# A change to a kernel

A Trainium2 kernel in Tile for eight cores. Each change is traced through the code before it is run; then its result is given, and at the end why.

## The inputs

From the reference program:

~~~python
D_MODEL = 2048
BATCH = 1
SEQ = 256
DEPTH = 2
HEAD_DIM = 128
N_HEADS_TOTAL = D_MODEL // HEAD_DIM
N_HEADS_C = N_HEADS_TOTAL // 4
N_HEADS_A = (N_HEADS_TOTAL - N_HEADS_C) // 2
N_HEADS_B = N_HEADS_TOTAL - N_HEADS_C - N_HEADS_A
DIFF_QK_DIM = HEAD_DIM // 2
WIDTH_A = N_HEADS_A * HEAD_DIM
WIDTH_B = N_HEADS_B * HEAD_DIM
WIDTH_C = N_HEADS_C * HEAD_DIM
MIX_WIDTH = WIDTH_A + WIDTH_B + WIDTH_C
IN_COLS = 3 * WIDTH_A + 3 * WIDTH_B + 2 * WIDTH_C
DILATION_PATTERNS = ((128, 1), (512, 4), (2048, 16))
BLK = 128
CHUNK = 128
ROPE_THETA = 500000.0
ROPE_FRACTION = 4
FFN_DIM = 5632
CONV_WIDTH = 3
EPS = 1e-6
kernel_name = "hybrid_dilated_diff_sgu_convffn"
_first_inputs = setup_float32
_narrow_inputs = setup_float32
~~~

The reference program's inputs, by name, type and shape, before any split over the cores:

~~~text
x: bfloat16 [1, 256, 2048]
norm_mix: bfloat16 [2, 2048]
w_in: bfloat16 [2, 2048, 5632]
lambda_q1: bfloat16 [2, 64]
lambda_k1: bfloat16 [2, 64]
lambda_q2: bfloat16 [2, 64]
lambda_k2: bfloat16 [2, 64]
diff_subln: bfloat16 [2, 128]
sgu_ln_g: bfloat16 [2, 512]
sgu_ln_b: bfloat16 [2, 512]
sgu_w: bfloat16 [2, 4, 128, 128]
sgu_b: bfloat16 [2, 4, 128]
w_out: bfloat16 [2, 2048, 2048]
norm_ffn: bfloat16 [2, 2048]
w_up: bfloat16 [2, 2048, 11264]
conv_w: bfloat16 [2, 3, 11264]
conv_b: bfloat16 [2, 11264]
w_down: bfloat16 [2, 5632, 2048]
norm_final: bfloat16 [2048]
~~~

## The kernel

This version passes the check below.

~~~python
import math
import numpy as np
import concourse.bass as bass
from concourse import mybir
ALU = mybir.AluOpType
AF = mybir.ActivationFunctionType
AX = mybir.AxisListType
BF = mybir.dt.bfloat16
F32 = mybir.dt.float32
P = 128
NC = 8
D = 2048
S = 256
KT = D // P
FSH = 704
UPW = 1472
FFN = 5632
EPS = 1e-6
NEG = -1e30
ALL = ("core_a", "core_b", "hbm")
def input_shard_spec():
    return {
        "w_out": (None, None, ALL),
        "w_down": (None, ALL, None),
        "norm_ffn": (None, ALL),
        "norm_final": (ALL,),
    }
def _tables():
    def rope(head_dim):
        rd = head_dim // 4
        inv = 1.0 / (500000.0 ** (np.arange(0, rd, 2, dtype=np.float64) / rd))
        ang = np.arange(S, dtype=np.float64)[:, None] * inv[None, :]
        return np.cos(ang).T, np.sin(ang).T
    cos = np.ones((2, P, S), np.float32)
    sin = np.zeros((2, P, S), np.float32)
    perm = np.zeros((2, P, P), np.float32)
    for kind, hd, starts in ((0, 128, (0,)), (1, 64, (0, 64))):
        c, s = rope(hd)
        n = c.shape[0]
        for st in starts:
            cos[kind, st : st + n] = c
            cos[kind, st + n : st + 2 * n] = c
            sin[kind, st : st + n] = s
            sin[kind, st + n : st + 2 * n] = s
            for i in range(n):
                perm[kind, st + n + i, st + i] = -1.0
                perm[kind, st + i, st + n + i] = 1.0
    q = np.arange(S)[:, None]
    k = np.arange(S)[None, :]
    d = q - k
    cnt = ((d >= 0) & (d <= 128)).astype(np.float64)
    cnt += (d >= 0) & (d % 4 == 0) & (d // 4 <= 128)
    cnt += (d >= 0) & (d % 16 == 0) & (d // 16 <= 128)
    full = np.full((2, S, S), NEG, np.float64)
    full[0][cnt > 0] = np.log(cnt[cnt > 0])
    full[1][d >= 0] = 0.0
    mask = -np.concatenate([full[:, :P, :P], full[:, P:, :]], axis=2)
    flags = np.zeros((NC, P, 8), np.float32)
    for r in range(NC):
        if r < 3:
            flags[r, :, 0] = -(128.0**-0.5)
        elif r < 6:
            flags[r, :64, 0] = -(64.0**-0.5)
            flags[r, 64:, 1] = -(64.0**-0.5)
            flags[r, :, 2] = 1.0
        else:
            flags[r, :, 4] = 1.0
        flags[r, :, 3] = 1.0 - flags[r, :, 2]
        flags[r, :, 6] = 128.0**0.5 * flags[r, :, 2]
        flags[r, :, 5] = 1.0 - flags[r, :, 4]
    kinds = [0, 0, 0, 1, 1, 1, 1, 1]
    trig = np.concatenate([cos, sin, perm], axis=2)[kinds]
    return trig.astype(np.float32), mask[kinds].astype(np.float32), flags
def kernel(tc, ins, outs):
    import ml_dtypes
    nc = tc.nc
    V, A, G, T, SY = nc.vector, nc.scalar, nc.gpsimd, nc.tensor, nc.sync
    trig_np, mask_np, flags_np = _tables()
    bf_np = ml_dtypes.bfloat16
    d_trig = nc.inline_tensor(trig_np.astype(bf_np), name="ctrig")
    d_mask = nc.inline_tensor(mask_np, name="cmask")
    d_flag = nc.inline_tensor(flags_np, name="cflag")
    d_id = nc.inline_tensor(np.eye(P, dtype=np.float32).astype(bf_np), name="cid")
    d_tri = nc.inline_tensor(np.triu(np.ones((P, P), np.float32)), name="ctri")
    out = outs[0]
    lam_init = [0.8 - 0.6 * math.exp(-0.3 * l) for l in range(2)]
    ps_ = SY.partition_id()
    pa_ = A.partition_id()
    pg_ = G.partition_id()
    with (
        tc.tile_pool(name="wts", bufs=1) as wts,
        tc.tile_pool(name="cst", bufs=1) as cst,
        tc.tile_pool(name="net", bufs=1) as net,
        tc.tile_pool(name="act", bufs=2) as act,
        tc.tile_pool(name="pacc", bufs=3, space=bass.MemoryType.PSUM) as pacc,
        tc.tile_pool(name="psc", bufs=1, space=bass.MemoryType.PSUM) as psc,
        tc.tile_pool(name="pmi", bufs=3, space=bass.MemoryType.PSUM) as pmi,
    ):
        xtt = wts.tile([P, 2, D], BF, tag="wup", name="xtt")
        xt = [xtt[:, h] for h in range(2)]
        for h in range(2):
            SY.dma_start(out=xt[h], in_=ins["x"][0, h * P : (h + 1) * P, :])
        ident = cst.tile([P, P], BF, name="ident")
        A.dma_start(out=ident[:], in_=d_id[:, :])
        g0r = cst.tile([16, P], BF, name="g0r")
        A.dma_start(out=g0r[:], in_=ins["norm_mix"][0].rearrange("(k p) -> k p", p=P))
        trig = cst.tile([P, 2 * S + P], BF, name="trig")
        A.dma_start(out=trig[:], in_=d_trig[bass.ds(pa_, 1)].rearrange("a p c -> (a p) c"))
        flag = cst.tile([P, 8], F32, name="flag")
        A.dma_start(out=flag[:], in_=d_flag[bass.ds(pa_, 1)].rearrange("a p c -> (a p) c"))
        xo = cst.tile([P, 2, 256], BF, name="xo")
        A.dma_start(out=xo[:], in_=ins["x"][0].rearrange("(h p) c -> p h c", p=P)[:, :, bass.ds(pa_ * 256, 256)])
        mask = cst.tile([P, 3 * P], F32, name="mask")
        A.dma_start(out=mask[:], in_=d_mask[bass.ds(pa_, 1)].rearrange("a p c -> (a p) c"))
        tri = cst.tile([P, P], F32, name="tri")
        G.dma_start(out=tri[:], in_=d_tri[:, :])
        w_in = [[None] * 3 for _ in range(2)]
        w_out, w_up, w_dn = [None] * 2, [None] * 2, [None] * 2
        qoff = ps_ * 256 + (ps_ // 3) * 1536
        koff = qoff + 768 - (ps_ // 6) * 768
        voff = qoff + 1536 - (ps_ // 6) * 1024
        why = "the core index is in range(8)"
        qoff, koff, voff = (
            nc.s_assert_within(SY.snap(v), 0, 5632 - 256, skip_runtime_bounds_check_because=why) for v in (qoff, koff, voff)
        )
        bulk = []
        def after(d, *others):
            for o in others:
                tc.add_manual_dep(
                    d.ins, o.ins.name,
                    mybir.DependencyInfo(mybir.DependencyClass.Sync, mybir.DependencyReason.DATA),
                    reason="bound the bulk loads in flight",
                )
        def pull(out, in_, gate=None):
            d = SY.dma_start(out=out, in_=in_)
            if len(bulk) >= 3 + 6:
                after(d, bulk[-3])
            if gate is not None:
                after(d, gate)
            bulk.append(d)
        def load_in(l):
            for j, off in ((2, voff), (0, qoff), (1, koff)):
                t = wts.tile([P, KT, 256], BF, name=f"win{j}")
                src = ins["w_in"][l].rearrange("(k p) c -> p k c", p=P)
                for c in range(2):
                    pull(out=t[:, c * 8 : c * 8 + 8, :], in_=src[:, c * 8 : c * 8 + 8, bass.ds(off, 256)])
                w_in[l][j] = t
        def load_out(l):
            t = wts.tile([P, KT, 256], BF, name="wout")
            for c in range(2):
                pull(out=t[:, c * 8 : c * 8 + 8], in_=ins["w_out"][l].rearrange("(k p) c -> p k c", p=P)[:, c * 8 : c * 8 + 8])
            w_out[l] = t
        def load_up(l, lo, hi, gate=None, extra=()):
            if lo == 0:
                w_up[l] = wts.tile([P, KT, UPW], BF, tag="wup", name="wup")
            t = w_up[l]
            src = ins["w_up"][l].rearrange("(k p) c -> p k c", p=P)
            extra = list(extra)
            for i in range(lo, hi):
                c, g = i // 2, i % 2
                pull(
                    out=t[:, 2 * c : 2 * c + 2, g * 768 : g * 768 + FSH],
                    in_=src[:, 2 * c : 2 * c + 2, bass.ds(ps_ * FSH + g * FFN, FSH)],
                    gate=gate if i == lo else None,
                )
                if extra:
                    extra.pop(0)()
        def fold_up(l):
            t = w_up[l]
            for c in range(2):
                G.tensor_copy(out=t[:, 8 * c : 8 * c + 8, FSH : FSH + 64], in_=t[:, 8 * c : 8 * c + 8, UPW - 64 : UPW])
        wdn = wts.tile([P, 6, D], BF, name="wdn")
        G.memset(wdn[64:128, 5, :], 0.0)
        def load_dn(l, gate=None):
            for k in range(5):
                pull(out=wdn[:, k, :], in_=ins["w_down"][l][k * P : (k + 1) * P, :], gate=gate if k == 0 else None)
            pull(out=wdn[0:64, 5, :], in_=ins["w_down"][l][640:704, :])
        load_in(0)
        CV = 0
        rows1 = cst.tile([32, P], BF, name="rows1")
        G.memset(rows1[:], 0.0)
        rows = cst.tile([P, P], BF, name="rows")
        G.memset(rows[:], 0.0)
        lamr = cst.tile([P, 4, 2, 64], BF, name="lamr")
        sgw = cst.tile([P, 2, 2, P], BF, name="sgw")
        sgb = cst.tile([1, 2, 2, P], BF, name="sgb")
        coff = (pg_ // 7) * 2
        for l in range(2):
            G.dma_start(out=sgw[:, l], in_=ins["sgu_w"][l][bass.ds(coff, 2)].rearrange("g i j -> i g j"))
        G.dma_start(out=sgb[:], in_=ins["sgu_b"][:, bass.ds(coff, 2), :].unsqueeze(0))
        G.dma_start(out=rows1[0:2, :], in_=ins["diff_subln"][:, :])
        G.dma_start(out=rows1[2:6, :], in_=ins["sgu_ln_g"][:, bass.ds(coff * 128, 256)].rearrange("l (m p) -> l m p", p=P))
        G.dma_start(out=rows1[6:10, :], in_=ins["sgu_ln_b"][:, bass.ds(coff * 128, 256)].rearrange("l (m p) -> l m p", p=P))
        for i, n in enumerate(("lambda_q1", "lambda_k1", "lambda_q2", "lambda_k2")):
            G.dma_start(out=lamr[:, i], in_=ins[n][:, :].unsqueeze(0).broadcast_to([P, 2, 64]))
        small = []
        def srow(out, in_):
            small.append(lambda: SY.dma_start(out=out, in_=in_))
        srow(rows[88:92, :], ins["norm_ffn"].rearrange("l (m p) -> l m p", p=P))
        srow(rows[92:94, :], ins["norm_mix"][1][bass.ds(ps_ * 256, 256)].rearrange("(m p) -> m p", p=P))
        srow(rows[94:96, :], ins["norm_final"][:].rearrange("(m p) -> m p", p=P))
        for g in range(2):
            o = ps_ * FSH + g * FFN
            srow(rows[CV + 40 * g : CV + 40 * g + 30, :], ins["conv_w"][:, :, bass.ds(o, 640)].rearrange("l k (t p) -> (l k) t p", p=P))
            srow(rows[CV + 40 * g + 30 : CV + 40 * g + 40, :], ins["conv_b"][:, bass.ds(o, 640)].rearrange("l (t p) -> l t p", p=P))
            srow(rows[CV + 80 : CV + 86, 64 * g : 64 * g + 64], ins["conv_w"][:, :, bass.ds(o + 640, 64)].rearrange("l k p -> (l k) p"))
            srow(rows[CV + 86 : CV + 88, 64 * g : 64 * g + 64], ins["conv_b"][:, bass.ds(o + 640, 64)])
        def ccol(l, j, t):
            if t == 5:
                return CV + (80 + l * 3 + j if j < 3 else 86 + l)
            g, t = (0, t) if t < 5 else (1, t - 6)
            return CV + 40 * g + ((l * 3 + j) * 5 + t if j < 3 else 30 + l * 5 + t)
        load_out(0)
        ones = cst.tile([P, P], F32, name="ones")
        V.memset(ones[:], 1.0)
        onesb = cst.tile([P, P], BF, name="onesb")
        V.memset(onesb[:], 1.0)
        mhalf = cst.tile([P, 2], F32, name="mhalf")
        V.memset(mhalf[:], -0.5)
        gxf = [net.tile([P, NC * 258], BF, name=f"gx0{h}") for h in range(2)]
        gxa = [t[:, 0 : NC * 256].rearrange("p (r a f) -> p r a f", r=NC, a=2) for t in gxf]
        gxb = [net.tile([P, NC, 2, P], BF, name=f"gx1{h}")[:] for h in range(2)]
        gx = [[gxa, gxb]] * 2
        sq = [[[net.tile([P, NC, 1], F32, name=f"sq{l}{j}{h}") for h in range(2)] for j in range(2)] for l in range(2)]
        fin = [t[:].rearrange("p (r f) -> p r f", r=NC) for t in gxf]
        mixall = [[net.tile([P, NC, 2, P], BF, name=f"mx{h}") for h in range(2)]] * 2
        stat = [[net.tile([P, NC, 2], F32, name=f"st{l}{h}") for h in range(2)] for l in range(2)]
        rso = mixall
        rsi = [[net.tile([P, 16, P], BF, name=f"rsi{h}") for h in range(2)]] * 2
        outsb = [t[:] for t in gxf] + gxb + [t[:] for a in sq for b in a for t in b]
        outsb += [t[:] for t in mixall[0]] + [t[:] for a in stat for t in a]
        with tc.collective(
            replica_groups=[list(range(8))],
            shared_outs=outsb,
            sems=40,
        ) as cc:
            nsem = [0]
            def gather(dst, src):
                s = cc.sems[nsem[0]]
                nsem[0] += 1
                pat = "R p f -> S p R f" if len(src.shape) == 2 else "R p a f -> S p R a f"
                inc = cc.remote_dma_broadcast_einops(dst, src, remote_sem=s, repeat=pat)
                cc.wait_inc(s, inc, acquire=[dst])
            def rscatter(dst, src):
                s = cc.sems[nsem[0]]
                nsem[0] += 1
                inc = cc.remote_dma_broadcast_einops(dst, src, remote_sem=s, rearrange="R p S f -> S p R f")
                cc.wait_inc(s, inc, acquire=[dst])
            g0p = pmi.tile([P, 16], BF, name="mi")
            T.transpose(g0p[:], g0r[:], ident[0:16, 0:16])
            g0 = cst.tile([P, 16], F32, name="g0")
            V.tensor_copy(out=g0[:], in_=g0p[:])
            gx0 = [gx[0][0][h].rearrange("p r a f -> p (r a) f") for h in range(2)]
            xs = [cst.tile([P, 2, P], F32, name=f"xs{h}") for h in range(2)]
            ssq0 = [cst.tile([P, 1], F32, name=f"ssq0{h}") for h in range(2)]
            for h in range(2):
                A.activation(rsi[0][h][:].rearrange("p c f -> p (c f)"), xt[h], AF.Square, scale=D**-0.5, accum_out=ssq0[h][:])
                for c in range(4):
                    tp = pmi.tile([P, 4, P], BF, name="mi")
                    for i in range(4):
                        k = c * 4 + i
                        T.transpose(tp[:, i], xt[h][:, k * P : (k + 1) * P], ident[:])
                    V.tensor_tensor(out=gx0[h][:, c * 4 : c * 4 + 4], in0=tp[:], in1=g0[:, c * 4 : c * 4 + 4].unsqueeze(2).broadcast_to([P, 4, P]), op=ALU.mult)
            def own_x():
                for h in range(2):
                    tp = pmi.tile([P, 2, P], BF, name="mi")
                    for i in range(2):
                        T.transpose(tp[:, i], xo[:, h, i * P : (i + 1) * P], ident[:])
                    V.tensor_copy(out=xs[h][:], in_=tp[:])
            cols = cst.tile([P, P], F32, name="cols")
            cols1 = cst.tile([P, 32], F32, name="cols1")
            nlam = cst.tile([P, 2], F32, name="nlam")
            geff = cst.tile([P, 2], F32, name="geff")
            lng = cst.tile([P, 2, 2], F32, name="lng")
            wmT = [cst.tile([P, 2, P], BF, name=f"wmT{l}") for l in range(2)]
            BT = [cst.tile([P, 2, P], F32, name=f"BT{l}") for l in range(2)]
            def setup_cols():
                cp = pmi.tile([P, P], BF, name="mi")
                T.transpose(cp[:], rows[:], ident[:])
                V.tensor_copy(out=cols[:], in_=cp[:])
                V.tensor_scalar(out=cols[:, CV + 40 : CV + 80], in0=cols[:, CV + 40 : CV + 80], scalar1=0.5, scalar2=None, op0=ALU.mult)
                V.tensor_scalar(out=cols[64:128, CV + 80 : CV + 88], in0=cols[64:128, CV + 80 : CV + 88], scalar1=0.5, scalar2=None, op0=ALU.mult)
            def setup_lam():
                cp = pmi.tile([P, 32], BF, name="mi")
                T.transpose(cp[:], rows1[:], ident[0:32, 0:32])
                V.tensor_copy(out=cols1[:], in_=cp[:])
                lp = cst.tile([P, 2, 2, 64], F32, name="lp")
                V.tensor_tensor(out=lp[:], in0=lamr[:, 0::2], in1=lamr[:, 1::2], op=ALU.mult)
                ls = cst.tile([P, 2, 2], F32, name="ls")
                V.tensor_reduce(out=ls[:], in_=lp[:], axis=AX.X, op=ALU.add)
                le = cst.tile([P, 2, 2], F32, name="le")
                A.activation(le[:], ls[:], AF.Exp)
                for l in range(2):
                    V.tensor_sub(out=nlam[:, l : l + 1], in0=le[:, 1, l : l + 1], in1=le[:, 0, l : l + 1])
                    V.tensor_scalar(out=nlam[:, l : l + 1], in0=nlam[:, l : l + 1], scalar1=-lam_init[l], scalar2=flag[:, 2:3], op0=ALU.add, op1=ALU.mult)
                    V.tensor_scalar(out=geff[:, l : l + 1], in0=cols1[:, l : 1 + l], scalar1=1.0 - lam_init[l], scalar2=flag[:, 2:3], op0=ALU.mult, op1=ALU.mult)
                    V.tensor_scalar(out=geff[:, l : l + 1], in0=geff[:, l : l + 1], scalar1=flag[:, 3:4], scalar2=flag[:, 5:6], op0=ALU.add, op1=ALU.mult)
                    V.tensor_scalar(out=lng[:, l], in0=cols1[:, 2 + 2 * l : 4 + 2 * l], scalar1=flag[:, 4:5], scalar2=None, op0=ALU.mult)
            def setup_sgu(l):
                wp_ = pmi.tile([P, 2, P], BF, name="mi")
                for s in range(2):
                    T.transpose(wp_[:, s], sgw[:, l, s], ident[:])
                V.tensor_tensor(out=wmT[l][:], in0=wp_[:], in1=tri[:].unsqueeze(1).broadcast_to([P, 2, P]), op=ALU.mult)
                ra = pmi.tile([P, 2, 2, P], F32, name="mi")
                T.matmul(ra[:, 0], onesb[:], wmT[l][:], start=True, stop=True)
                T.matmul(ra[:, 1], onesb[0:1, :], sgb[:, l], start=True, stop=True)
                rb = cst.tile([P, 2, P], F32, name="rb")
                for s in range(2):
                    V.tensor_scalar(out=rb[:, s], in0=ra[:, 0, s], scalar1=cols1[:, 6 + 2 * l + s : 7 + 2 * l + s], scalar2=None, op0=ALU.mult)
                V.tensor_tensor(out=rb[:], in0=rb[:], in1=ra[:, 1], op=ALU.add)
                V.tensor_scalar(out=BT[l][:], in0=rb[:], scalar1=flag[:, 4:5], scalar2=None, op0=ALU.mult)
            def rsqrt(out, x, eps):
                if eps is not None:
                    G.tensor_scalar(out=out, in0=x, scalar1=eps, scalar2=None, op0=ALU.add)
                    x = out
                G.tensor_tensor(out=out, in0=x, in1=mhalf[:, 0 : x.shape[1]], op=ALU.pow)
            def rstd_of(ms, eps=EPS):
                r = act.tile([P, 1], F32, name="rr", bufs=4)
                rsqrt(r[:], ms, eps)
                return r
            def bcast(r):
                dg = act.tile([P, P], F32, name="dg")
                V.tensor_scalar(out=dg[:], in0=ident[:], scalar1=r[:], scalar2=None, op0=ALU.mult)
                pr = pmi.tile([P, P], F32, name="mi")
                T.matmul(pr[:], ones[:], dg[:], start=True, stop=True)
                R = act.tile([P, P], F32, name="R", bufs=4)
                V.tensor_copy(out=R[:], in_=pr[:])
                return R
            def rstd_from(sqt):
                tot = act.tile([P, 1], F32, name="tot")
                V.tensor_reduce(out=tot[:], in_=sqt.rearrange("p r o -> p o r"), axis=AX.X, op=ALU.add)
                return rstd_of(tot[:], None)
            kT = [cst.tile([P, 2, S], BF, name="kT")] * 2
            vS = [cst.tile([P, 2, 256], BF, name="vS")] * 2
            ub = [cst.tile([P, 11, S + 2], BF, name=f"ub{l}") for l in range(1)] * 2
            V.memset(ub[0][:, :, 0:2], 0.0)
            hb = [cst.tile([P, 6, P], BF, name=f"hb{h}") for h in range(2)]
            for h in range(2):
                V.memset(hb[h][64:128, 5], 0.0)
            def sumsq(h):
                x2 = act.tile([P, 2, P], BF, name="x2")
                A.activation(x2[:], xs[h][:], AF.Square)
                pq = pmi.tile([P, 1], F32, name="mi")
                for m in range(2):
                    T.matmul(pq[:], x2[:, m], onesb[:, 0:1], start=(m == 0), stop=(m == 1))
                return pq
            def scaled(h, gcol):
                g = act.tile([P, 2, P], BF, name="gxs")
                for m in range(2):
                    V.tensor_scalar(out=g[:, m], in0=xs[h][:, m], scalar1=cols[:, gcol + m : gcol + m + 1], scalar2=None, op0=ALU.mult)
                return g
            def send_x(h, gcol, dst, dsq):
                g = scaled(h, gcol)
                gather(dst, g[:])
                pq = sumsq(h)
                sqs = act.tile([P, 1], F32, name="sqs")
                V.tensor_scalar(out=sqs[:], in0=pq[:], scalar1=1.0 / D, scalar2=EPS / NC, op0=ALU.mult, op1=ALU.add)
                gather(dsq[:], sqs[:])
            def xk(l, j, h, k):
                return gx[l][j][h][:, k // 2, k % 2]
            class Mixer:
                def __init__(m, l, h):
                    m.l, m.h = l, h
                    m.nk = (h + 1) * P
                    m.hs = slice(h * P, (h + 1) * P)
                def pre(m):
                    l, h = m.l, m.h
                    m.r = rstd_of(ssq0[h][:]) if l == 0 else rstd_from(sq[l][0][h][:])
                    m.R = bcast(m.r)
                    m.cr = act.tile([P, 2, P], BF, name="cr")
                    V.tensor_tensor(out=m.cr[:, 0], in0=trig[:, h * P : (h + 1) * P], in1=m.R[:], op=ALU.mult)
                    V.tensor_tensor(out=m.cr[:, 1], in0=trig[:, S + h * P : S + (h + 1) * P], in1=m.R[:], op=ALU.mult)
                def pv_(m):
                    m.vac = pacc.tile([P, 256], F32, name="acc")
                    for k in range(KT):
                        T.matmul(m.vac[:], xk(m.l, 0, m.h, k), w_in[m.l][2][:, k, :], start=(k == 0), stop=(k == KT - 1))
                def ev(m):
                    m.gv = act.tile([P, 256], F32, name="gv")
                    st = act.tile([P, 2], F32, name="stl")
                    A.activation(m.gv[:], m.vac[:], AF.Gelu, scale=m.r[:], accum_out=st[:, 0:1])
                    gj = act.tile([P, 256], BF, name="gj")
                    A.activation(gj[:], m.gv[:], AF.Square, scale=512.0**-0.5, accum_out=st[:, 1:2])
                    gather(stat[m.l][m.h][:], st[:])
                    A.activation(vS[m.l][:, m.h], m.vac[:], AF.Copy, scale=m.r[:])
                def pq_(m, c0=0, c1=4):
                    if c0 == 0:
                        m.acc = pacc.tile([P, 4, P], F32, name="acc")
                    for c in range(c0, c1):
                        for k in range(KT):
                            T.matmul(m.acc[:, c], w_in[m.l][c // 2][:, k, (c % 2) * P : (c % 2 + 1) * P], xk(m.l, 0, m.h, k), start=(k == 0), stop=(k == KT - 1))
                def eu(m):
                    m.uR = act.tile([P, 2, P], BF, name="uR")
                    V.tensor_tensor(out=m.uR[:], in0=m.acc[:, 0:2], in1=m.R[:].unsqueeze(1).broadcast_to([P, 2, P]), op=ALU.mult)
                def gelu_u(m):
                    m.gu = act.tile([P, 2, P], BF, name="gu")
                    A.activation(m.gu[:], m.uR[:], AF.Gelu)
                def rot(m):
                    l = m.l
                    raw = act.tile([P, 4, P], BF, name="raw")
                    m.gate = A.activation(raw[:], m.acc[:], AF.Copy)
                    rot = pmi.tile([P, 4, P], F32, name="mi")
                    T.matmul(rot[:], trig[:, 2 * S :], raw[:], start=True, stop=True)
                    t1 = act.tile([P, 4, P], BF, name="t1")
                    V.tensor_tensor(out=t1[:], in0=raw[:], in1=m.cr[:, 0:1].broadcast_to([P, 4, P]), op=ALU.mult)
                    t2 = act.tile([P, 4, P], BF, name="t2", bufs=1)
                    V.tensor_tensor(out=t2[:], in0=rot[:], in1=m.cr[:, 1:2].broadcast_to([P, 4, P]), op=ALU.mult)
                    qr = act.tile([P, 2, P], BF, name="qr")
                    V.tensor_tensor(out=qr[:], in0=t1[:, 0:2], in1=t2[:, 0:2], op=ALU.add)
                    m.qm = act.tile([P, 2, 2, P], BF, name="qm")
                    A.activation(m.qm[:, 0], qr[:], AF.Copy, scale=flag[:, 0:1])
                    V.tensor_tensor(out=kT[l][:, :, m.hs], in0=t1[:, 2:4], in1=t2[:, 2:4], op=ALU.add)
                    V.tensor_scalar(out=m.qm[:, 1], in0=qr[:], scalar1=flag[:, 1:2], scalar2=None, op0=ALU.mult)
                def sc(m):
                    nk, l = m.nk, m.l
                    mk = mask[:, 0:P] if m.h == 0 else mask[:, P:]
                    mx = act.tile([P, 4], F32, name="mx")
                    m.E = act.tile([P, 2, 2, S], BF, name="E", bufs=1)
                    m.sl = act.tile([P, 4], F32, name="sl")
                    m.dg = act.tile([P, 4, P], BF, name="pdg")
                    scs = []
                    for s in range(2):
                        sc = psc.tile([P, 2, S], F32, name=f"sc{s}")
                        for j in range(2):
                            T.matmul(sc[:, j, 0:nk], m.qm[:, j, s], kT[l][:, s, 0:nk], start=True, stop=True)
                        scs.append(sc)
                    for s in range(2):
                        sm = act.tile([P, 2, S], F32, name="sm")
                        for j in range(2):
                            i = 2 * s + j
                            V.tensor_tensor_reduce(
                                out=sm[:, j, 0:nk], in0=scs[s][:, j, 0:nk], in1=mk, scale=1.0, scalar=3.0e38,
                                op0=ALU.add, op1=ALU.min, accum_out=mx[:, i : i + 1],
                            )
                            A.activation(m.E[:, s, j, 0:nk], sm[:, j, 0:nk], AF.Exp, scale=-1.0, bias=mx[:, i : i + 1], accum_out=m.sl[:, i : i + 1])
                def tr(m):
                    h, l = m.h, m.l
                    rl = act.tile([P, 4], F32, name="rl")
                    tp = pmi.tile([P, 2, 2, P], F32, name="mi")
                    pT = act.tile([P, 2, 2, P], BF, name="pT")
                    m.pT = pT
                    for s in range(2):
                        V.reciprocal(out=rl[:, 2 * s : 2 * s + 2], in_=m.sl[:, 2 * s : 2 * s + 2])
                        A.activation(m.dg[:, 2 * s], ident[:], AF.Copy, scale=rl[:, 2 * s : 2 * s + 1])
                        V.tensor_scalar(out=m.dg[:, 2 * s + 1], in0=ident[:], scalar1=rl[:, 2 * s + 1 : 2 * s + 2], scalar2=nlam[:, l : l + 1], op0=ALU.mult, op1=ALU.mult)
                        for kb in range(h + 1):
                            for j in range(2):
                                T.matmul(tp[:, s, kb], m.E[:, s, j, kb * P : (kb + 1) * P], m.dg[:, 2 * s + j], start=(j == 0), stop=(j == 1))
                    A.activation(pT[:, 0, 0 : h + 1], tp[:, 0, 0 : h + 1], AF.Copy)
                    V.tensor_copy(out=pT[:, 1, 0 : h + 1], in_=tp[:, 1, 0 : h + 1])
                def pv(m):
                    h, l = m.h, m.l
                    o = pmi.tile([P, 2, P], F32, name="mi")
                    for s in range(2):
                        for kb in range(h + 1):
                            T.matmul(o[:, s], m.pT[:, s, kb], vS[l][:, kb, s * P : (s + 1) * P], start=(kb == 0), stop=(kb == h))
                    os_ = act.tile([P, 2], F32, name="os")
                    oj = act.tile([P, 2, P], BF, name="oj")
                    for s in range(2):
                        A.activation(oj[:, s], o[:, s], AF.Square, accum_out=os_[:, s : s + 1])
                    orr = act.tile([P, 2], F32, name="orr")
                    rsqrt(orr[:], os_[:], P * EPS)
                    V.tensor_scalar(out=orr[:], in0=orr[:], scalar1=flag[:, 6:7], scalar2=flag[:, 3:4], op0=ALU.mult, op1=ALU.add)
                    m.on = act.tile([P, 2, P], BF, name="on")
                    V.tensor_scalar(out=m.on[:, 0], in0=o[:, 0], scalar1=orr[:, 0:1], scalar2=None, op0=ALU.mult)
                    A.activation(m.on[:, 1], o[:, 1], AF.Copy, scale=orr[:, 1:2])
                def ln(m):
                    l, h = m.l, m.h
                    st = stat[l][h]
                    ms = act.tile([P, 4], F32, name="ms")
                    V.tensor_tensor(out=ms[:, 0:2], in0=st[:, 6], in1=st[:, 7], op=ALU.add)
                    V.tensor_scalar(out=ms[:, 2:3], in0=ms[:, 0:1], scalar1=-1.0 / 512, scalar2=None, op0=ALU.mult)
                    V.scalar_tensor_tensor(out=ms[:, 3:4], in0=ms[:, 2:3], scalar=ms[:, 2:3], in1=ms[:, 1:2], op0=ALU.mult, op1=ALU.subtract)
                    V.tensor_scalar(out=ms[:, 3:4], in0=ms[:, 3:4], scalar1=-1.0, scalar2=0.0, op0=ALU.mult, op1=ALU.max)
                    vr = act.tile([P, 1], F32, name="vr")
                    rsqrt(vr[:], ms[:, 3:4], EPS)
                    m.vh = act.tile([P, 256], BF, name="vh")
                    V.tensor_scalar(out=m.vh[:], in0=m.gv[:], scalar1=ms[:, 2:3], scalar2=vr[:], op0=ALU.add, op1=ALU.mult)
                def y(m):
                    l = m.l
                    yp = pmi.tile([P, 2, P], F32, name="mi")
                    for s in range(2):
                        T.matmul(yp[:, s], m.vh[:, s * P : (s + 1) * P], wmT[l][:, s], start=True, stop=True)
                    m.yc = act.tile([P, 2, P], F32, name="yc")
                    for s in range(2):
                        V.scalar_tensor_tensor(out=m.yc[:, s], in0=yp[:, s], scalar=lng[:, l, s : s + 1], in1=BT[l][:, s], op0=ALU.mult, op1=ALU.add)
                def yu(m):
                    V.tensor_tensor(out=m.yc[:], in0=m.yc[:], in1=m.gu[:], op=ALU.mult)
                def join(m):
                    op_ = pmi.tile([P, 2, P], BF, name="mi")
                    for s in range(2):
                        T.transpose(op_[:, s], m.on[:, s], ident[:])
                    mx_ = act.tile([P, 2, P], BF, name="mix")
                    V.scalar_tensor_tensor(out=mx_[:], in0=op_[:], scalar=geff[:, m.l : m.l + 1], in1=m.yc[:], op0=ALU.mult, op1=ALU.add)
                    gather(mixall[m.l][m.h][:], mx_[:])
            def outproj(l, h):
                acc = pacc.tile([P, 2, P], F32, name="acc")
                for m in range(2):
                    for k in range(KT):
                        T.matmul(acc[:, m], w_out[l][:, k, m * P : (m + 1) * P], mixall[l][h][:, k // 2, k % 2], start=(k == 0), stop=(k == KT - 1))
                V.tensor_tensor(out=xs[h][:], in0=xs[h][:], in1=acc[:], op=ALU.add)
                send_x(h, 88 + 2 * l, gx[l][1][h], sq[l][1][h])
            GROUPS = [[0, 1, 6, 7], [2, 3, 8, 9], [4, 10, 5]]
            class Ffn:
                def __init__(m, l, h):
                    m.l, m.h = l, h
                def pre(m):
                    m.R = bcast(rstd_from(sq[m.l][1][m.h][:]))
                def group(m, gi):
                    l, h = m.l, m.h
                    u, R, lo = ub[l], m.R, h * P
                    grp = GROUPS[gi]
                    n = len(grp)
                    acc = pacc.tile([P, 4, P], F32, name="acc")
                    for i, t in enumerate(grp):
                        for k in range(KT):
                            o = t * P if t < 6 else 768 + (t - 6) * P
                            w = w_up[l][:, k, o : o + P]
                            T.matmul(acc[:, i], w, xk(l, 1, h, k), start=(k == 0), stop=(k == KT - 1))
                    c = act.tile([P, 4, P], BF, name="cc")
                    m1 = act.tile([P, 4, P], BF, name="m1")
                    if n == 4:
                        for i, t in ((0, grp[0]), (2, grp[2])):
                            m.gate = V.tensor_tensor(out=u[:, t : t + 2, 2 + lo : 2 + lo + P], in0=acc[:, i : i + 2], in1=R[:].unsqueeze(1).broadcast_to([P, 2, P]), op=ALU.mult)
                    else:
                        for i, t in enumerate(grp):
                            V.tensor_tensor(out=u[:, t, 2 + lo : 2 + lo + P], in0=acc[:, i], in1=R[:], op=ALU.mult)
                    for i, t in enumerate(grp):
                        w = lambda j: cols[:, ccol(l, j, t) : ccol(l, j, t) + 1]
                        A.activation(c[:, i], u[:, t, lo + 2 : lo + 2 + P], AF.Identity, bias=w(3), scale=w(2))
                        A.activation(m1[:, i], u[:, t, lo + 1 : lo + 1 + P], AF.Copy, scale=w(1))
                        V.scalar_tensor_tensor(out=c[:, i], in0=u[:, t, lo : lo + P], scalar=w(0), in1=c[:, i], op0=ALU.mult, op1=ALU.add)
                    V.tensor_tensor(out=c[:, 0:n], in0=c[:, 0:n], in1=m1[:, 0:n], op=ALU.add)
                    th = act.tile([P, 2, P], BF, name="th")
                    gsl = c[:, 0:2] if n == 4 else c[:, 0:3:2]
                    A.activation(th[:], gsl, AF.Tanh, scale=0.5)
                    V.scalar_tensor_tensor(out=th[:], in0=th[:], scalar=1.0, in1=gsl, op0=ALU.add, op1=ALU.mult)
                    if n == 4:
                        V.tensor_tensor(out=hb[h][:, grp[0] : grp[0] + 2], in0=th[:], in1=c[:, 2:4], op=ALU.mult)
                    else:
                        V.tensor_tensor(out=hb[h][:, 4], in0=th[:, 0], in1=c[:, 1], op=ALU.mult)
                        V.tensor_tensor(out=hb[h][0:64, 5], in0=th[0:64, 1], in1=c[64:128, 2], op=ALU.mult)
            def down(l, h):
                for q in range(4):
                    acc = pacc.tile([P, 4, P], F32, name="acc")
                    for i in range(4):
                        ct = q * 4 + i
                        for k in range(6):
                            T.matmul(acc[:, i], wdn[:, k, ct * P : (ct + 1) * P], hb[h][:, k], start=(k == 0), stop=(k == 5))
                    if q % 2 == 0:
                        A.activation(rsi[l][h][:, q * 4 : q * 4 + 4], acc[:], AF.Copy)
                    else:
                        V.tensor_copy(out=rsi[l][h][:, q * 4 : q * 4 + 4], in_=acc[:])
                rscatter(rso[l][h][:].rearrange("p r m f -> p r (m f)"), rsi[l][h][:].rearrange("p (s m) f -> p s (m f)", m=2))
            def sum_send(l, h):
                sm = pacc.tile([P, 2, P], F32, name="acc")
                for r in range(NC):
                    T.matmul(sm[:].rearrange("p m f -> p (m f)"), ident[:], rso[l][h][:, r].rearrange("p m f -> p (m f)"), start=(r == 0), stop=(r == NC - 1))
                V.tensor_tensor(out=xs[h][:], in0=xs[h][:], in1=sm[:], op=ALU.add)
                if l == 0:
                    send_x(h, 92, gx[1][0][h], sq[1][0][h])
                else:
                    final_send(h)
            def final_send(h):
                g = scaled(h, 94)
                pq = sumsq(h)
                fp = pmi.tile([P, 2, P], BF, name="mi")
                for m in range(2):
                    T.transpose(fp[:, m], g[:, m], ident[:])
                fs = act.tile([P, 129], F32, name="fs")
                V.tensor_scalar(out=fs[:, 128:129], in0=pq[:], scalar1=1.0 / D, scalar2=EPS / NC, op0=ALU.mult, op1=ALU.add)
                V.tensor_copy(out=fs[:, 0:128].bitcast(BF), in_=fp[:].rearrange("p m f -> p (m f)"))
                gather(fin[h].bitcast(F32), fs[:])
            def final_out(h):
                r = rstd_from(fin[h].bitcast(F32)[:, :, 128:129])
                ob = rsi[1][h][:].rearrange("p c f -> p (c f)").rearrange("p (r f) -> p r f", r=NC)
                V.tensor_scalar(out=ob, in0=fin[h][:, :, 0:256], scalar1=r[:], scalar2=None, op0=ALU.mult)
                SY.dma_start(out=out[0, h * P : (h + 1) * P, :], in_=rsi[1][h][:].rearrange("p c f -> p (c f)"))
            for l in range(2):
                a, b = Mixer(l, 0), Mixer(l, 1)
                if l == 0:
                    a.pre()
                    b.pre()
                    a.pv_()
                    a.ev()
                    b.pv_()
                    b.ev()
                    load_up(0, 0, 16, extra=small)
                    load_dn(0)
                    setup_lam()
                    a.pq_(0, 2)
                    a.eu()
                    a.gelu_u()
                    b.pq_(0, 2)
                    b.eu()
                    setup_sgu(0)
                    a.pq_(2, 4)
                    a.rot()
                    b.pq_(2, 4)
                    a.ln()
                    own_x()
                else:
                    a = a1
                    a.rot()
                    load_up(1, 9, 16, gate=a.gate)
                    b.pre()
                    a.ln()
                    a.sc()
                    b.pv_()
                    b.ev()
                    b.pq_()
                    b.eu()
                if l == 0:
                    a.sc()
                b.rot()
                a.y()
                a.yu()
                a.tr()
                a.pv()
                b.ln()
                b.sc()
                a.join()
                if l == 0:
                    setup_cols()
                b.gelu_u()
                b.y()
                b.tr()
                outproj(l, 0)
                b.yu()
                b.pv()
                b.join()
                if l == 0:
                    load_in(1)
                    setup_sgu(1)
                fold_up(l)
                f0, f1 = Ffn(l, 0), Ffn(l, 1)
                f0.pre()
                f0.group(0)
                outproj(l, 1)
                if l == 0:
                    load_out(1)
                else:
                    load_dn(1, gate=f0.gate)
                f0.group(1)
                f1.pre()
                f0.group(2)
                f1.group(0)
                down(l, 0)
                f1.group(1)
                sum_send(l, 0)
                f1.group(2)
                if l == 0:
                    load_up(1, 0, 9)
                down(l, 1)
                if l == 0:
                    a1 = Mixer(1, 0)
                    a1.pre()
                    a1.pv_()
                    a1.ev()
                    a1.pq_(0, 2)
                    a1.eu()
                    a1.gelu_u()
                    sum_send(l, 1)
                    a1.pq_(2, 4)
                else:
                    final_out(0)
                    sum_send(l, 1)
                    final_out(1)
~~~

## The check

Each version is built for the chip and then run in the instruction-level simulator with its race detector on. The run must end, and the outputs must be finite and agree with the reference within bounds. A version can fail by a data race, a semaphore race, a deadlock, NaN or inf, wrong values, a read of memory that it has not written, or a refusal by the build. The simulator fills memory that was never written with NaN and refuses most reads of bytes that still belong to an earlier tile. Tile gives a tile its slot at its first write; tiles of one tag take their slots in the order in which the code first writes them, while other ready work may be reordered; a deadlock over slots is found when the kernel is built.

## Change 1, to the kernel above

~~~diff
--- before.py
+++ after.py
@@ -133,7 +133,7 @@
                 )
         def pull(out, in_, gate=None):
             d = SY.dma_start(out=out, in_=in_)
-            if len(bulk) >= 3 + 6:
+            if len(bulk) >= 3:
                 after(d, bulk[-3])
             if gate is not None:
                 after(d, gate)
@@ -191,8 +191,6 @@
         G.dma_start(out=rows1[0:2, :], in_=ins["diff_subln"][:, :])
         G.dma_start(out=rows1[2:6, :], in_=ins["sgu_ln_g"][:, bass.ds(coff * 128, 256)].rearrange("l (m p) -> l m p", p=P))
         G.dma_start(out=rows1[6:10, :], in_=ins["sgu_ln_b"][:, bass.ds(coff * 128, 256)].rearrange("l (m p) -> l m p", p=P))
-        for i, n in enumerate(("lambda_q1", "lambda_k1", "lambda_q2", "lambda_k2")):
-            G.dma_start(out=lamr[:, i], in_=ins[n][:, :].unsqueeze(0).broadcast_to([P, 2, 64]))
         small = []
         def srow(out, in_):
             small.append(lambda: SY.dma_start(out=out, in_=in_))
@@ -229,11 +227,10 @@
         rsi = [[net.tile([P, 16, P], BF, name=f"rsi{h}") for h in range(2)]] * 2
         outsb = [t[:] for t in gxf] + gxb + [t[:] for a in sq for b in a for t in b]
         outsb += [t[:] for t in mixall[0]] + [t[:] for a in stat for t in a]
-        with tc.collective(
-            replica_groups=[list(range(8))],
-            shared_outs=outsb,
-            sems=40,
-        ) as cc:
+        with (
+            tc.collective(replica_groups=[list(range(8))], shared_outs=outsb, sems=40) as cc,
+            tc.manual_schedule(),
+        ):
             nsem = [0]
             def gather(dst, src):
                 s = cc.sems[nsem[0]]
@@ -280,6 +277,9 @@
                 V.tensor_copy(out=cols[:], in_=cp[:])
                 V.tensor_scalar(out=cols[:, CV + 40 : CV + 80], in0=cols[:, CV + 40 : CV + 80], scalar1=0.5, scalar2=None, op0=ALU.mult)
                 V.tensor_scalar(out=cols[64:128, CV + 80 : CV + 88], in0=cols[64:128, CV + 80 : CV + 88], scalar1=0.5, scalar2=None, op0=ALU.mult)
+            def load_lam():
+                for i, n in enumerate(("lambda_q1", "lambda_k1", "lambda_q2", "lambda_k2")):
+                    G.dma_start(out=lamr[:, i], in_=ins[n][:, :].unsqueeze(0).broadcast_to([P, 2, 64]))
             def setup_lam():
                 cp = pmi.tile([P, 32], BF, name="mi")
                 T.transpose(cp[:], rows1[:], ident[0:32, 0:32])
@@ -394,21 +394,23 @@
                 def gelu_u(m):
                     m.gu = act.tile([P, 2, P], BF, name="gu")
                     A.activation(m.gu[:], m.uR[:], AF.Gelu)
-                def rot(m):
-                    l = m.l
-                    raw = act.tile([P, 4, P], BF, name="raw")
-                    m.gate = A.activation(raw[:], m.acc[:], AF.Copy)
-                    rot = pmi.tile([P, 4, P], F32, name="mi")
+                def rope(m, part):
+                    l, c = m.l, slice(2 * part, 2 * part + 2)
+                    raw = act.tile([P, 2, P], BF, name="raw")
+                    m.gate = A.activation(raw[:], m.acc[:, c], AF.Copy)
+                    rot = pmi.tile([P, 2, P], F32, name="mi")
                     T.matmul(rot[:], trig[:, 2 * S :], raw[:], start=True, stop=True)
-                    t1 = act.tile([P, 4, P], BF, name="t1")
-                    V.tensor_tensor(out=t1[:], in0=raw[:], in1=m.cr[:, 0:1].broadcast_to([P, 4, P]), op=ALU.mult)
-                    t2 = act.tile([P, 4, P], BF, name="t2", bufs=1)
-                    V.tensor_tensor(out=t2[:], in0=rot[:], in1=m.cr[:, 1:2].broadcast_to([P, 4, P]), op=ALU.mult)
+                    t1 = act.tile([P, 2, P], BF, name="t1")
+                    V.tensor_tensor(out=t1[:], in0=raw[:], in1=m.cr[:, 0:1].broadcast_to([P, 2, P]), op=ALU.mult)
+                    t2 = act.tile([P, 2, P], BF, name="t2")
+                    V.tensor_tensor(out=t2[:], in0=rot[:], in1=m.cr[:, 1:2].broadcast_to([P, 2, P]), op=ALU.mult)
+                    if part == 1:
+                        V.tensor_tensor(out=kT[l][:, :, m.hs], in0=t1[:], in1=t2[:], op=ALU.add)
+                        return
                     qr = act.tile([P, 2, P], BF, name="qr")
-                    V.tensor_tensor(out=qr[:], in0=t1[:, 0:2], in1=t2[:, 0:2], op=ALU.add)
+                    V.tensor_tensor(out=qr[:], in0=t1[:], in1=t2[:], op=ALU.add)
                     m.qm = act.tile([P, 2, 2, P], BF, name="qm")
                     A.activation(m.qm[:, 0], qr[:], AF.Copy, scale=flag[:, 0:1])
-                    V.tensor_tensor(out=kT[l][:, :, m.hs], in0=t1[:, 2:4], in1=t2[:, 2:4], op=ALU.add)
                     V.tensor_scalar(out=m.qm[:, 1], in0=qr[:], scalar1=flag[:, 1:2], scalar2=None, op0=ALU.mult)
                 def sc(m):
                     nk, l = m.nk, m.l
@@ -502,20 +504,24 @@
             GROUPS = [[0, 1, 6, 7], [2, 3, 8, 9], [4, 10, 5]]
             class Ffn:
                 def __init__(m, l, h):
-                    m.l, m.h = l, h
+                    m.l, m.h, m.acc = l, h, {}
                 def pre(m):
                     m.R = bcast(rstd_from(sq[m.l][1][m.h][:]))
-                def group(m, gi):
+                def mm(m, gi):
                     l, h = m.l, m.h
-                    u, R, lo = ub[l], m.R, h * P
                     grp = GROUPS[gi]
-                    n = len(grp)
                     acc = pacc.tile([P, 4, P], F32, name="acc")
                     for i, t in enumerate(grp):
                         for k in range(KT):
                             o = t * P if t < 6 else 768 + (t - 6) * P
                             w = w_up[l][:, k, o : o + P]
                             T.matmul(acc[:, i], w, xk(l, 1, h, k), start=(k == 0), stop=(k == KT - 1))
+                    m.acc[gi] = acc
+                def ev(m, gi):
+                    l, h = m.l, m.h
+                    u, R, lo = ub[l], m.R, h * P
+                    grp, acc = GROUPS[gi], m.acc[gi]
+                    n = len(grp)
                     c = act.tile([P, 4, P], BF, name="cc")
                     m1 = act.tile([P, 4, P], BF, name="m1")
                     if n == 4:
@@ -575,92 +581,118 @@
                 ob = rsi[1][h][:].rearrange("p c f -> p (c f)").rearrange("p (r f) -> p r f", r=NC)
                 V.tensor_scalar(out=ob, in0=fin[h][:, :, 0:256], scalar1=r[:], scalar2=None, op0=ALU.mult)
                 SY.dma_start(out=out[0, h * P : (h + 1) * P, :], in_=rsi[1][h][:].rearrange("p c f -> p (c f)"))
+            a, b = Mixer(0, 0), Mixer(0, 1)
+            load_up(0, 0, 16, extra=small)
+            load_dn(0)
             for l in range(2):
-                a, b = Mixer(l, 0), Mixer(l, 1)
                 if l == 0:
+                    a.pv_()
                     a.pre()
-                    b.pre()
-                    a.pv_()
                     a.ev()
                     b.pv_()
+                    b.pre()
                     b.ev()
-                    load_up(0, 0, 16, extra=small)
-                    load_dn(0)
-                    setup_lam()
+                    load_lam()
                     a.pq_(0, 2)
                     a.eu()
                     a.gelu_u()
+                    a.rope(0)
                     b.pq_(0, 2)
                     b.eu()
+                    b.rope(0)
                     setup_sgu(0)
                     a.pq_(2, 4)
-                    a.rot()
+                    a.rope(1)
                     b.pq_(2, 4)
+                    setup_lam()
+                    a.sc()
+                    b.rope(1)
                     a.ln()
+                    a.y()
+                    a.yu()
+                    a.tr()
+                    a.pv()
+                    b.sc()
                     own_x()
+                    a.join()
+                    b.ln()
+                    b.y()
+                    b.tr()
+                    b.gelu_u()
+                    b.pv()
+                    b.yu()
+                    setup_cols()
+                    b.join()
+                    outproj(0, 0)
+                    setup_sgu(1)
+                    load_in(1)
                 else:
-                    a = a1
-                    a.rot()
+                    b = Mixer(1, 1)
                     load_up(1, 9, 16, gate=a.gate)
+                    a.sc()
+                    a.ln()
+                    a.y()
+                    a.yu()
+                    b.pv_()
                     b.pre()
-                    a.ln()
-                    a.sc()
-                    b.pv_()
+                    a.tr()
+                    b.pq_(0, 1)
+                    a.pv()
+                    b.pq_(1, 2)
+                    b.rope(0)
+                    b.pq_(2, 3)
+                    a.join()
+                    b.pq_(3, 4)
+                    b.rope(1)
+                    b.sc()
+                    b.eu()
+                    outproj(1, 0)
+                    b.tr()
                     b.ev()
-                    b.pq_()
-                    b.eu()
-                if l == 0:
-                    a.sc()
-                b.rot()
-                a.y()
-                a.yu()
-                a.tr()
-                a.pv()
-                b.ln()
-                b.sc()
-                a.join()
-                if l == 0:
-                    setup_cols()
-                b.gelu_u()
-                b.y()
-                b.tr()
-                outproj(l, 0)
-                b.yu()
-                b.pv()
-                b.join()
-                if l == 0:
-                    load_in(1)
-                    setup_sgu(1)
+                    b.gelu_u()
+                    b.pv()
+                    b.ln()
+                    b.y()
+                    b.yu()
+                    b.join()
                 fold_up(l)
                 f0, f1 = Ffn(l, 0), Ffn(l, 1)
+                f0.mm(0)
                 f0.pre()
-                f0.group(0)
+                f0.ev(0)
                 outproj(l, 1)
                 if l == 0:
                     load_out(1)
                 else:
                     load_dn(1, gate=f0.gate)
-                f0.group(1)
+                f0.mm(1)
+                f0.ev(1)
+                f0.mm(2)
                 f1.pre()
-                f0.group(2)
-                f1.group(0)
+                f0.ev(2)
+                f1.mm(0)
+                f1.ev(0)
                 down(l, 0)
-                f1.group(1)
+                f1.mm(1)
                 sum_send(l, 0)
-                f1.group(2)
+                f1.ev(1)
+                f1.mm(2)
+                f1.ev(2)
                 if l == 0:
                     load_up(1, 0, 9)
                 down(l, 1)
                 if l == 0:
-                    a1 = Mixer(1, 0)
-                    a1.pre()
-                    a1.pv_()
-                    a1.ev()
-                    a1.pq_(0, 2)
-                    a1.eu()
-                    a1.gelu_u()
+                    a = Mixer(1, 0)
+                    a.pv_()
+                    a.pre()
+                    a.ev()
+                    a.pq_(0, 2)
+                    a.eu()
+                    a.gelu_u()
+                    a.rope(0)
                     sum_send(l, 1)
-                    a1.pq_(2, 4)
+                    a.pq_(2, 4)
+                    a.rope(1)
                 else:
                     final_out(0)
                     sum_send(l, 1)
~~~

### Trace

1. The hunks, in the diff's order.
 - `pull`: the chaining threshold drops from 9 bulk loads to 3 (SY queue, `bulk`).
 - The four `lamr` loads leave the setup block and return as `load_lam()`, called later on the Pool queue.
 - `tc.manual_schedule()` is entered beside the collective (`sems=40` unchanged).
 - `rot` becomes `rope(part)`: `raw`, `t1`, `t2`, `rot` are halved to `[P, 2, P]`, and `t2` loses `bufs=1`.
 - `Ffn.group` is split into `mm` and `ev`, with `m.acc` now a dict.
 - The driver is reordered: `load_up(0, ...)` and `load_dn(0)` come first, and `pre`, `setup_lam`, `setup_sgu`, `sc`, `ln`, `y`, `tr`, `ev` move. `a1` becomes `a`.

2. `pull`. Does waiting on `bulk[-3]` make a cycle? The fourth load waits on the first, the fifth on the second. Every edge points to a load issued earlier on SY. The gate of `load_up(1, 9, 16, gate=a.gate)` uses the `A.activation` of `a.rope(1)`, and that of `load_dn(1, gate=f0.gate)` a `V.tensor_tensor` of `f0.ev(0)`; each was written before its load. No cycle arises here.

3. `wup` slot. `xtt` and `w_up[0]` share one slot (`bufs=1`). The readers of `xt` are the Square and the transposes in the early loop, all written before `load_up(0, 0, 16, ...)`. `w_up[1]` is first written by `load_up(1, 0, 9)`, after `f1.mm(2)`, the last reader of `w_up[0]`. The slot order holds.

4. `rope`. Part 0 reads `m.acc[:, 0:2]`, part 1 `m.acc[:, 2:4]`; `raw` has shape `[P, 2, P]`, and the moving operand is 256 columns, 1 KiB per partition of fp32 output, inside a bank. `cr[:, 0:1].broadcast_to([P, 2, P])` matches. `qm` is made in part 0 and `kT` in part 1; `sc` follows both for each half in both layers. In layer 1, PE writes `acc[:, 2]` in the bank that part 0 reads; the Trainium skill's PSUM page makes an overlap there a collision, and Tile orders same-bank pairs of two engines, so this closes. Each `c` group finishes its 16 matmuls before the next `start`, so clearing bits does not hurt stored sums.

5. `acc` slots (3). Layer 0: the two `vac` tiles are freed by `a.ev` and `b.ev`; `a.acc` and `b.acc` live to their `rope(1)`; `outproj(0, 0)` comes later. Middle: `f1.mm(1)` holds one while `sum_send` takes another. Layer 1: `b.vac` lives until `b.ev`, `b.acc` until `b.eu`, and `outproj(1, 0)` comes after `b.eu`. No more than two are live at the next first write, so three slots suffice.

6. Two-slot tags. `E` (`bufs=1`): `a.tr` precedes `b.sc` in both layers. `qm`: a, b, then a of layer 1 after layer 0's `b.sc`. `gv`: `a.ln` in layer 1 precedes `b.ev`. `yc`: `a.join` precedes `b.y`. `R` and `rr` have four slots; the fifth `R`, that of layer 1's `a`, replaces one last read by `a.eu` in layer 0. No slot cycle is found.

7. Shared buffers across cores. `gx`, `mixall` and `rso` are still reused through data chains: `a.join` of layer 1 needs every core's `sum_send(0, 0)`, which is what reads `rso[0]`. The reorder does not cut that chain.

8. `load_lam` and `setup_lam`. `lamr` is written by `load_lam()`, before `setup_lam()`. `nlam` is read in `tr`, after `setup_lam()`. `lng` is read in `a.y()`, also after it. `geff` is read in `join`, later still. These four are in order.

9. `cols1`. Its only writer is in `setup_lam`: `V.tensor_copy(out=cols1[:], in_=cp[:])`. Who reads it besides `setup_lam`? `setup_sgu`: `V.tensor_scalar(out=rb[:, s], in0=ra[:, 0, s], scalar1=cols1[:, 6 + 2 * l + s : 7 + 2 * l + s], ...)`. For `l = 0` the columns are 6 and 7.
 Before the change, `setup_lam()` stood ahead of `a.pq_(0, 2)` and hence of `setup_sgu(0)`. After it, the order is `load_lam()`, `a.pq_(0, 2)`, ..., `b.rope(0)`, `setup_sgu(0)`, `a.pq_(2, 4)`, `a.rope(1)`, `b.pq_(2, 4)`, `setup_lam()`.
 Does any earlier line fill `cols1`? `cst.tile([P, 32], F32, name="cols1")` only declares it, and no memset names it; `rows1` is cleared and loaded, but that is the source tile. So the read of `cols1[:, 6:7]` is traced before any write. A dependency tracker working in program order has no producer to attach, and the later copy can only be ordered after the read. Both instructions are on Vector, whose queue the Trainium skill calls strict FIFO; even another order of scheduling would not supply the missing producer.

10. Consequence. Had the read gone through, the unwritten scalar would be NaN, `rb` would be NaN, and `BT[0] = rb * flag[:, 4:5]` would be NaN even where the flag is 0; that reaches `yc` and `mixall`. The unwritten read itself comes first. `setup_sgu(1)` falls after `setup_lam()` and is sound.

11. Remaining places. `setup_cols()` precedes `outproj(0, 0)`, where `scaled` first reads `cols`; `own_x()` fills `xs` before that too. `f0.ev` reads `cols` later. `b.ev` in layer 1 fills `vS[:, 1]` before `b.pv`. These hold.

12. Forecast. The deciding fault is certain on every core and every schedule: `setup_sgu(0)` consumes `cols1` before `setup_lam()` writes it. NaN would be its successor, not its first sign. The version should fail on a read of memory that was never written.

Verdict before the run: it reads memory that it has not written, or goes out of bounds (chance of passing: 3 in 100).

### Result

The version read memory that it had not written, or went out of bounds.

~~~text
concourse.bass_interp.WorkerFailure: Worker process crashed during simulation: 1 (exit code 1), 2 (exit code 1), 3 (exit code 1), 4 (exit code 1), 5 (exit code 1), 6 (exit code 1), 7 (exit code 1), 8 (exit code 1)
Worker 1 raised RuntimeError: Attempt to read data for sbuf tensor cols1_255 (id: 53) accessed memory that's uninitialized
(The other workers' errors are in this exception's `raised`, and on stderr.)
~~~

## Trying a fix

Step 9 of the trace found this fault: `cols1_255` in the message is the tile `cols1`, read by `setup_sgu(0)` before `setup_lam()` fills it, and worker 1 reports it uninitialized. The repair fills `cols1` earlier but leaves the lambda arithmetic late, as the change intends.

~~~diff
--- before.py
+++ after.py
@@ -281,8 +281,9 @@
                 for i, n in enumerate(("lambda_q1", "lambda_k1", "lambda_q2", "lambda_k2")):
                     G.dma_start(out=lamr[:, i], in_=ins[n][:, :].unsqueeze(0).broadcast_to([P, 2, 64]))
-            def setup_lam():
+            def setup_cols1():
                 cp = pmi.tile([P, 32], BF, name="mi")
                 T.transpose(cp[:], rows1[:], ident[0:32, 0:32])
                 V.tensor_copy(out=cols1[:], in_=cp[:])
+            def setup_lam():
                 lp = cst.tile([P, 2, 2, 64], F32, name="lp")
                 V.tensor_tensor(out=lp[:], in0=lamr[:, 0::2], in1=lamr[:, 1::2], op=ALU.mult)
@@ -601,4 +602,5 @@
                     b.eu()
                     b.rope(0)
+                    setup_cols1()
                     setup_sgu(0)
                     a.pq_(2, 4)
~~~

`setup_cols1()` now writes all 32 columns before `setup_sgu(0)` reads columns 6 and 7, and `setup_lam()` and `setup_sgu(1)` read them later. Its source `rows1` is cleared and loaded in the setup block. The extra `mi` tile only moves earlier, followed by `wp_` and `ra`, within three slots, and no space is added. What remains is a slot cycle from the moved `mi` tile, or a race in the reordered driver that the early stop hid; the chains recounted show none. Chance of passing: 85 in 100.

The patched version passed the check.

The run confirms that filling `cols1` before `setup_sgu(0)` ends the unwritten read, and that no second fault shows behind it; the patched version was not run on a chip. The patch cures the fault. It gives up only the late place of the `rows1` transpose and copy, which now stand ahead of `setup_sgu(0)` in the manual order. Moving the whole `setup_lam()` there would, by the code, also mend it, since `load_lam()` already stands earlier (not run). The other hunks passed together and were not tested singly.

## Why change 1 failed

The rule that decides the case is that memory must be written before it is read; it comes from the message and the stated check, and the order of the calls comes from the code. Before the change, `setup_lam()` stood first and protected these lines.

A chip would be harmed too: `rb` would take leftover SBUF bytes as the `sgu_ln_b` factors, and on the cores whose `flag[:, 4:5]` is 1 they pass into `BT[0]` and the output (not run).

The trace in hindsight. Step 9 decided it, and the message confirms the tile.

Step 5 holds. When `outproj(1, 0)` first writes its tile in layer 1, only `b.vac` is still live: `b.rope(0)`, `b.rope(1)` and `b.eu()` have read `b.acc` before it, and `b.ev()` comes after. At the other first writes at most one other `acc` tile is live.

The failing version was built and reached the simulator, so the build found no deadlock over slots, which bears out the slot claims of steps 3, 5 and 6. The stopped run left the rest of steps 3 to 7 unsettled. The patched version keeps those lines and ran to the end with the race detector on, so no race or deadlock showed in them.

To carry over. When a setup call is moved later in a reordered driver, list every tile it writes as a side product and check that each reader, here `setup_sgu(0)` for `cols1`, still comes after it.
